# A change to a kernel

A Trainium2 kernel in Tile. Each change is traced through the code before it is run; then its result is given, and at the end why.

## The inputs

From the reference program:

~~~python
D_MODEL = 1024
BATCH = 1
SEQ = 512
DEPTH = 1
SSD_EXPAND = 2
SSD_D_INNER = SSD_EXPAND * D_MODEL
SSD_HEAD_DIM = 64
SSD_N_HEADS = SSD_D_INNER // SSD_HEAD_DIM
SSD_N_GROUPS = 4
SSD_D_STATE = 128
SSD_CONV = 4
SSD_CHUNK = 128
SSD_CONV_DIM = SSD_D_INNER + 2 * SSD_N_GROUPS * SSD_D_STATE
ATT_HEAD_DIM = 64
ATT_N_HEADS = D_MODEL // ATT_HEAD_DIM
ATT_N_KV = 4
ATT_WINDOW = 128
ATT_BLOCK = 128
ATT_SCALE = ATT_HEAD_DIM ** -0.5
ROPE_THETA = 500000.0
ROPE_DIM = ATT_HEAD_DIM // 4
MOE_N_GROUPS = 8
MOE_EXPERTS_PER_GROUP = 8
MOE_N_EXPERTS = MOE_N_GROUPS * MOE_EXPERTS_PER_GROUP
MOE_TOP_K = 2
MOE_D_FF = 256
MOE_BLOCK = 128
RMS_EPS = 1e-6
COL_Z = SSD_D_INNER
COL_XBC = SSD_CONV_DIM
COL_DT = SSD_N_HEADS
COL_Q = ATT_N_HEADS * ATT_HEAD_DIM
COL_K = ATT_N_KV * ATT_HEAD_DIM
COL_V = ATT_N_KV * ATT_HEAD_DIM
COL_GATE = D_MODEL
IN_COLS = COL_Z + COL_XBC + COL_DT + COL_Q + COL_K + COL_V + 2 * COL_GATE
DEPTH_2 = 2
N_META = 16
BLOCK_Q = 128
SB_HEADS = 16
EPS = 1e-6
def setup_inputs(seed=0):
    out = dict(first_inputs(seed))
    for name, value in second_inputs(seed + 1).items():
        if name != "x":
            out[name + "_2"] = value
    return out
def setup_inputs(seed=0):
    import zlib
    import numpy as np
    out = dict(_drawn_inputs(seed))
    spreads = {}
    factors = {'ssd_norm_g': 2.845,
     'q_norm_g': 8.0,
     'k_norm_g': 7.701,
     'sinks': 64.0,
     'b_router_group': 4.063,
     'b_router_expert': 4.328,
     'kv_norm_g_2': 2.823,
     'kv_k_norm_g_2': 6.59,
     'b_norm_g_2': 5.737,
     'b_q_norm_g_2': 5.703,
     'b_subln_g_2': 3.027}
    for name, (base, spread) in spreads.items():
        noise = np.random.default_rng([zlib.crc32(name.encode()), seed]).standard_normal(out[name].shape)
        drawn = base * np.exp(spread * noise) if base else spread * noise
        out[name] = __import__('jax').numpy.asarray(drawn.astype(out[name].dtype))
    for name, factor in factors.items():
        out[name] = (out[name] * factor).astype(out[name].dtype)
    return out
~~~

## The kernel

This version passes the check below. Parts that the changes do not touch are left out, as marked.

~~~python
import math
from contextlib import ExitStack, contextmanager
import numpy as np
import concourse.bass as bass
import concourse.tile as tile
from concourse import mybir
F32 = mybir.dt.float32
F32R = mybir.dt.float32r
BF16 = mybir.dt.bfloat16
I32 = mybir.dt.int32
AF = mybir.ActivationFunctionType
ALU = mybir.AluOpType
AX = mybir.AxisListType
# ... lines 14 to 18 left out
T2 = 528
EPS = 1e-6
NEG = -1.0e30
C_ID, C_TRI, C_SWA, C_DIFF, C_SBM, C_SBL, C_LT, C_IOTA = 0, 128, 256, 512, 640, 768, 896, 1024
# ... lines 23 to 55 left out
class K:
    def __init__(self, ctx, tc, I, O):
        self.ctx, self.tc, self.nc, self.I, self.O = ctx, tc, tc.nc, I, O
# ... lines 59 to 70 left out
        self.ident = self.c[:, C_ID:C_ID + 128]
# ... lines 72 to 80 left out
    NS, slot = 44, 516
    CAP, GE = 48, 5
    NRAW, NSPL = 3, 2
    mn = 0
    def S(self, dt=F32, name="s"):
        return self.act.tile([128, self.slot], dt, tag="s", bufs=self.NS, name=name)
# ... lines 87 to 90 left out
    def P(self, tag="m", bufs=6, name="pm"):
        return self.ps.tile([128, 512], F32, tag=tag, bufs=bufs, name=name)
    def pin(self, ins):
        return self.tc.keep_in_program_order(ins)
# ... lines 95 to 103 left out
    def PD(self):
        self.pd_n += 1
        if (0, self.pd_n % 3 == 0, self.pd_n % 4)[self.wide]:
            return self.P(name="pd")
        return self.P(tag="d", bufs=2, name="pd")
# ... lines 109 to 113 left out
    def load_split(self, src, w, K=8, g=None):
        *_, W = self.split_steps(self.load(src, w), w, K, g)
        return W
    def split_steps(self, raw, w, K=8, g=None):
# ... lines 118 to 130 left out
        self.units = units
# ... lines 132 to 152 left out
        W, p = self.unit
        for _ in p:
# ... lines 155 to 171 left out
    def mm3(self, out, ah, al, bh, bl, K=8, start=True, stop=True):
        for _ in self.mm3s(out, ah, al, bh, bl, K, K, start, stop):
            pass
    def mm3s(self, out, ah, al, bh, bl, K, step, start=True, stop=True):
# ... lines 176 to 183 left out
    def mm(self, *a, **kw):
        self.nc.tensor.matmul(*a, **kw)
    @contextmanager
    def in_order(self, *engines):
        nc, pin = self.nc, self.pin
# ... lines 189 to 200 left out
    def evac(self, out, in_, scale=None):
        self.evac_n += 1
        if not self.evac_n % 2:
            self.nc.scalar.activation(out, in_, AF.Copy, scale=1.0 if scale is None else scale)
        elif scale is None:
            self.nc.vector.tensor_copy(out, in_)
        else:
            self.nc.vector.tensor_scalar(out, in_, scale, None, op0=ALU.mult)
    def rsqrt(self, out, ss, scale, n, name="rs", rows=128):
        nc = self.nc
        w, bufs = (8, 4) if n <= 8 else (80, 2)
# ... lines 212 to 220 left out
        self.nc.gpsimd.dma_start(t, bass.AP(tensor=src.tensor, offset=src.offset, ap=[[0, 128], [1, w]]))
# ... lines 222 to 245 left out
        nc, tc, I = self.nc, self.tc, self.I
# ... lines 247 to 320 left out
        acc = [[None] * 2 for _ in range(4)]
# ... lines 322 to 348 left out
        for _ in self.ssd_out(3, self.last_norm, acc):
# ... lines 350 to 381 left out
        nc, sm, I = self.nc, self.sm, self.I
# ... lines 383 to 405 left out
        rows = slice(t * 128, (t + 1) * 128)
# ... lines 407 to 417 left out
    def h2_split(self, N, t0, t1):
        nc = self.nc
        for t in range(t0, t1):
            for h in N["h2"][t]:
                hi, lo = self.X("h2h"), self.X("h2l")
# ... lines 423 to 450 left out
        nc.vector.tensor_reduce(m, v, axis=AX.X, op=ALU.max)
        nc.vector.tensor_tensor(ix, v, bc(m), op=ALU.is_equal)
        nc.vector.scalar_tensor_tensor(ix, ix, -float(n), io, op0=ALU.mult, op1=ALU.add)
        nc.vector.tensor_reduce(f, ix, axis=AX.X, op=ALU.min)
        nc.vector.tensor_tensor(oh, ix, bc(f), op=ALU.is_equal)
        return m, oh, f
    def router(self):
        nc, pool, rt, CAP = self.nc, self.mt, self.rt, self.CAP
        lg = self.lg
        V = nc.vector
        T = lambda shape, name, dt=F32: rt.tile(shape, dt, name=name)
        K = lambda shape, name, dt=F32: pool.tile(shape, dt, name=name)
# ... lines 463 to 471 left out
        V.tensor_reduce(el, el4, axis=AX.X, op=ALU.add)
        v1, oh1, f1 = self.first_max(el, 8, "a")
        el2 = T([128, 4, 8], "el2")
        V.scalar_tensor_tensor(el2, oh1, NEG, el, op0=ALU.mult, op1=ALU.add)
        v2, oh2, f2 = self.first_max(el2, 8, "b")
        oh = T([128, 4, 8], "oh12")
        V.tensor_tensor(oh, oh1, oh2, op=ALU.add)
# ... lines 479 to 483 left out
        pp, pc = self.P(), self.P()
# ... lines 485 to 499 left out
        jk = lambda: self.mp.tile([128, 512], F32, tag="lo", bufs=2, name="jk").rearrange("p (k t e) -> p k t e", k=2, t=4)
# ... lines 501 to 506 left out
        eid, rank, slot = T([128, 8], "eid"), K([128, 8], "rank"), K([128, 8], "slot")
        self.slot_of = slot
# ... lines 509 to 513 left out
        V.tensor_scalar(slot, rank, float(CAP), 8192.0, op0=ALU.is_ge, op1=ALU.mult)
        V.tensor_tensor(eid, eid, rank, op=ALU.add)
        V.tensor_tensor(slot, slot, eid, op=ALU.add)
        slots = K([128, 8, 16], "slots")
        self.slots = [slots[:, 4 * k:4 * k + 4] for k in range(2)]
        V.scalar_tensor_tensor(slots, self.iota[:, 0:16].unsqueeze(1).to_broadcast([128, 8, 16]), -float(CAP * self.GE), bc(slot, 16, 8), op0=ALU.mult, op1=ALU.add)
        yield
        V = self.PV
# ... lines 522 to 531 left out
        pw = self.P()
        for i, (A, B) in enumerate(ab):
            self.pin(nc.tensor.matmul(pw[0:64 + CAP, 0:64], lhsT=A, rhs=B, start=i == 0, stop=i == 7))
        self.idx = K([64 + CAP, 64], "idx", I32)
# ... lines 536 to 543 left out
        V.tensor_reduce(pg, e, axis=AX.X, op=ALU.add)
        V.reciprocal(pg, pg)
        V.tensor_scalar(s, e2, 1.0, None, op0=ALU.add)
        V.reciprocal(s, s)
        gw = self.gw = [K([128, 4], "gw0"), K([128, 4], "gw1")]
        V.tensor_tensor(gw[0], s, pg, op=ALU.mult)
        V.tensor_tensor(gw[1], gw[0], e2, op=ALU.mult)
    def slot_rows(self, out, v, f):
        V = self.PV
        V.tensor_scalar(f, v, 0.0, 1.0e6, op0=ALU.is_equal, op1=ALU.mult)
        V.scalar_tensor_tensor(f, f, self.half[0:64 + self.CAP], v, op0=ALU.add, op1=ALU.add)
        V.tensor_copy(out, f)
    def moe(self):
        nc, tc, I, CAP = self.nc, self.tc, self.I, self.CAP
        V = nc.vector
        pool = tc.tile_pool
        with pool(name="mt", bufs=1) as self.mt, pool(name="mr", bufs=1) as self.mr, pool(name="mp", bufs=1) as self.mp:
            cs = self.mt.tile([128, NALL - NCONST], F32, name="iota")
            nc.sync.dma_start(cs, I["consts"][:, NCONST:])
# ... lines 563 to 568 stand in the diff
            self.xgs = [self.mp.tile([128, 8, GE, CAP], F32, tag="xg", bufs=2, name="xg") for _ in range(2)]
            self.sgs = [self.mp.tile([128, 256], F32, tag="sg", bufs=2, name="sg") for _ in range(2)]
            self.ys = [self.mp.tile([128, 512], F32, tag="ys", bufs=3, name="ys") for _ in range(3)]
            for x in self.sgs + self.ys:
# ... lines 573 to 590 left out
            for e in range(64):
# ... lines 592 to 616 left out
                if e == 1:
                    self.full = nc.values_load(self.mxi[0:1, 0:1], min_val=0, max_val=512,
# ... lines 619 to 625 stand in the diff
                    mt = self.mp.tile([16, 1024], F32, tag="perm", bufs=2, name="meta")
                    nc.sync.dma_start(mt, I["meta"])
                if e == 59:
# ... lines 629 to 631 left out
                    hT = [self.hp.tile([128, T2], F32, tag="h", bufs=8, name="hT") for _ in range(8)]
# ... lines 633 to 641 left out
                    x2 = [self.cb.tile([128, 2048], F32, name="x2a"), self.st_tile("wl")]
                    x2 = [x2[t // 2][:, t % 2 * 1024:t % 2 * 1024 + 1024] for t in range(4)]
                    for t in range(4):
                        nc.sync.dma_start(x2[t], self.x2_d[t * 128:(t + 1) * 128])
                if e == 60:
                    pm = self.P()
                    for k in range(8):
                        self.pin(nc.tensor.transpose(pm[:, k * 16:(k + 1) * 16], mt[:, k * 128:(k + 1) * 128], self.ident[0:16, 0:16]))
                    for k in range(8):
                        nc.scalar.activation(hT[k][:, 0:16], pm[:, k * 16:(k + 1) * 16], AF.Copy)
                    self.last_rows()
                if e == 61:
                    ys = []
                    for t in range(4):
# ... lines 656 to 663 stand in the diff
                            for k in range(2):
                                V.scalar_tensor_tensor(x2[t][:, c], ys[t][:, 1024 * k + 512 * i:1024 * k + 512 * i + 512], self.gw[k][:, t:t + 1], x2[t][:, c],
# ... lines 666 to 675 left out
    def a_units(self):
        W = self.I["a_w_o"]
        return [(self.I["a_w_qkv"][i + hg], 2048, 8) for hg in range(4) for i in (0, 4, 8)] + [(W[u][:, :1280], 1280, 5) for u in range(4)] \
            + [(W[u][:, 1280:], 768, 3) for u in range(4)]
# ... lines 680 to 707 stand in the diff
        wd = [self.moe_raw(e + x, 2) for x in range(2)]
        for m in range(2):
            p = self.P()
            for f in range(2):
                for x in range(2):
                    self.pin(nc.tensor.matmul(p[64 * x:64 * x + 64, :], lhsT=hz[j][:, x, f], rhs=wd[x][:, 1024 * f + 512 * m:1024 * f + 512 * m + 512],
                                              start=f == 0, stop=f == 1))
            c = slice(512 * m, 512 * m + 512)
            self.split_to(self.ysp[j][:, 0, c], self.ysp[j][:, 1, c], p, self.last_w[:, j:j + 1])
# ... lines 717 to 733 left out
    def group(self, g):
        nc, CAP, GE = self.nc, self.CAP, self.GE
        V = self.PV
        perm = self.mp.tile([128, 4, 256], F32R, tag="perm", bufs=2, name="perm")
# ... lines 738 to 741 left out
        V = nc.vector
        xg = self.xgs[g % 2]
        def rows(k, p):
            p3 = p.rearrange("p (k c) -> p k c", k=2)[:, :, 0:CAP * GE]
            self.evac(xg[:, k:k + 2].rearrange("p k e c -> p k (e c)"), p3)
        if not g:
            for k0 in (0, 4):
                pp = [self.P() for _ in range(2)]
# ... lines 750 to 767 left out
    def overflow(self):
        nc, tc, I, CAP = self.nc, self.tc, self.I, self.CAP
        NB, NM = 1024 // CAP + 1, 511 // CAP + 1
        V = nc.vector
        pa, tab, ph, pq, py, po = [self.P() for _ in range(6)]
        w = self.mp.tile([128, 4, 256], F32R, tag="perm", bufs=2, name="ow").rearrange("p a b -> p (a b)").bitcast(F32)
        hid = self.mp.tile([128, 256], F32, tag="lo", bufs=2, name="ohid")[0:CAP]
        hT = self.mp.tile([128, 2 * CAP], F32, tag="hT", bufs=2, name="ohT")
        idx = self.c[:, C_IOTA:C_IOTA + 64]
        S = 64 + CAP
        with tc.If(self.full > CAP):
            with tc.tile_pool(name="ov", bufs=1, side="right") as ov:
                T = lambda shape, name, dt=F32: ov.tile(shape, dt, name=name)
# ... lines 781 to 803 left out
                for k in range(2):
                    m, bp, pp = T([128, 4], f"om{k}"), T([128, 4], f"obp{k}"), T([128, 4], f"opp{k}")
# ... lines 806 to 821 left out
                rows = T([S, NB], "orow", I32)
# ... lines 823 to 828 left out
                with tc.For_i(0, n, 1) as i:
                    ex = nc.values_load(ebi[0:1, bass.ds(i, 1)], engines=[ET.SP], min_val=0, max_val=63,
                                        skip_runtime_bounds_check_because="an expert's number")
                    rc = ov.tile([S, 1], I32, name="orc")
                    V.tensor_copy(rc, rows[:, bass.ds(i, 1)])
                    perm = [ov.tile([128, CAP], F32, tag="opm", bufs=4, name="opm") for _ in range(4)]
# ... lines 835 to 849 left out
                    for j in range(2):
                        for k in range(8):
                            if k % 4 == 0:
                                nc.sync.dma_start(w, I["w_moe"][bass.ds(ex, 1), j, :, 256 * k:256 * k + 1024].rearrange("o p c -> (o p) c"))
                            nc.tensor.matmul(ph[0:CAP, 256 * j:256 * j + 256], lhsT=xt[:, k * CAP:(k + 1) * CAP], rhs=w[:, k % 4 * 256:k % 4 * 256 + 256],
                                             start=k == 0, stop=k == 7)
                    nc.scalar.activation(hid, ph[0:CAP, 0:256], AF.Silu)
                    V.tensor_tensor(hid, hid, ph[0:CAP, 256:512], op=ALU.mult)
                    for f in range(2):
                        nc.tensor.transpose(pq[:, f * CAP:(f + 1) * CAP], hid[:, f * 128:(f + 1) * 128], self.ident[0:CAP, 0:CAP])
                    V.tensor_copy(hT, pq[:, :2 * CAP])
                    for f in range(2):
                        nc.sync.dma_start(w, I["w_moe"][bass.ds(ex, 1), 2, :, 1024 * f:1024 * f + 1024].rearrange("o p c -> (o p) c"))
                        for m in range(2):
                            nc.tensor.matmul(py[64 * m:64 * m + CAP, :], lhsT=hT[:, f * CAP:(f + 1) * CAP], rhs=w[:, 512 * m:512 * m + 512], start=f == 0, stop=f == 1)
# ... lines 865 to 873 stand in the diff
        return self.ring[self.mn % len(self.ring)] if self.mn < 171 else ("mr", self.NMP)
    def moe_load(self, n):
        for _ in range(n):
            e, j = self.morder.pop(0)
            raw = self.moe_tile()
            self.pin(self.nc.sync.dma_start(raw, self.I["w_moe"][e, j]))
# ... lines 880 to 884 left out
    def moe_raw(self, e, j):
        while (e, j) not in self.mw:
            self.moe_load(1)
        return self.mw.pop((e, j))
# ... lines 889 to 893 left out
    def expert_l(self, e, p):
        CAP = self.CAP
        sg = self.sgs[e % 2]
        lo = self.mp.tile([128, 256], F32, tag="lo", bufs=2, name="lo")[64:64 + CAP]
# ... lines 898 to 900 left out
    def expert_t(self, sg, hz=None):
        nc, CAP = self.nc, self.CAP
        pt = self.P()
        for f in range(2):
            self.pin(nc.tensor.transpose(pt[:, f * 128:f * 128 + 128], sg[:, f * 128:(f + 1) * 128], self.ident))
        if hz is not None:
            self.evac(hz[:, :, 0:CAP], pt[:, 0:256].rearrange("p (f c) -> p f c", f=2)[:, :, 0:CAP])
            return
        hT = self.mp.tile([128, 2 * CAP], F32, tag="hT", bufs=2, name="hT")
        self.evac(hT.rearrange("p (f c) -> p f c", f=2), pt[:, 0:256].rearrange("p (f c) -> p f c", f=2)[:, :, 0:CAP])
        return hT
    def expert_d(self, hT, e):
        nc, CAP = self.nc, self.CAP
        wd = self.moe_raw(e, 2)
        py = self.P()
        for f in range(2):
            for m in range(2):
                self.pin(nc.tensor.matmul(py[64 * m:64 * m + CAP, :], lhsT=hT[:, f * CAP:(f + 1) * CAP],
                                          rhs=wd[:, 1024 * f + 512 * m:1024 * f + 512 * m + 512], start=f == 0, stop=f == 1))
# ... lines 920 to 926 stand in the diff
        self.PV.tensor_copy(pf, posi)
# ... lines 928 to 984 left out
        at = self.S(name="acT")
# ... lines 986 to 990 left out
        V = nc.vector
# ... lines 992 to 1018 left out
        S = []
# ... lines 1020 to 1038 left out
    def swa_qk(self, dq, kd, kv, qc, kc, out):
        nc = self.nc
        V = nc.vector
# ... lines 1042 to 1047 left out
        ks, kl = [self.S(F32R, name=x)[:, :512] for x in ("ks", "kl")]
        self.split_to(ks, kl, p, kc)
        yield
        qs = []
        for j in (2 * kv, 2 * kv + 1):
            p = turn(lambda t: dq[t][j // 4][:, j % 4 * 128:(j % 4 + 1) * 128])
            for par in range(2):
                s = self.S(F32R, name="qs")[:, :512]
                a, o = slice(64 * par, 64 * par + 64), slice(64 - 64 * par, 128 - 64 * par)
                nc.scalar.activation(s[a], p[a], AF.Copy, scale=qc[a])
                V.scalar_tensor_tensor(s[o], p[a], qc[a], s[a].bitcast(F32), op0=ALU.mult, op1=ALU.subtract)
                qs.append(s)
            yield
        out += [ks, kl, qs]
    def swa_scores(self, S, kv, n, mask, snk):
# ... lines 1063 to 1065 left out
        x0 = max(n - 1, 0) * 128
        qs = slice(n * 128, (n + 1) * 128)
        ks, kl, qq = S
        pp = []
# ... lines 1070 to 1081 stand in the diff
        for par in range(2):
            s = self.S(name="sc")
            sv = s[:, :512].rearrange("p (i k) -> p i k", i=2)
            pv = pp[par].rearrange("p (i k) -> p i k", i=2)
            for i in range(2):
                nc.vector.tensor_tensor_reduce(sv[:, i, :nk], pv[:, i, :nk], mask[:, k0:], 1.0, NEG, op0=ALU.add, op1=ALU.max, accum_out=mx[:, par * 2 + i:par * 2 + i + 1])
# ... lines 1088 to 1093 left out
        nc.vector.tensor_tensor(es.rearrange("p (a i) -> p a i", a=2), sk, mx2, op=ALU.subtract)
        nc.vector.tensor_scalar(nm, mx, -1.0, None, op0=ALU.mult)
        nc.scalar.activation(es, es, AF.Exp)
        for par in range(2):
# ... lines 1098 to 1102 left out
        for par in range(2):
# ... lines 1104 to 1107 left out
    def swa_turn(self, kv, n, sc):
        nc = self.nc
        w = []
        for hf in range(2 if n else 1):
            pt = self.P()
            for j in range(4):
                par, i = j // 2, j % 2
# ... lines 1115 to 1118 left out
    def swa_values(self, dq, kv, n, w):
        nc = self.nc
        qs = slice(n * 128, (n + 1) * 128)
# ... lines 1122 to 1135 left out
    def dense_x(self, conv, u0, u1, W=()):
# ... lines 1137 to 1180 left out
    def dense_g(self):
        nc = self.nc
        gate_d = self.gate_d
        for which in range(2):
            for n in range(4):
                wh, wl = self.load_split(self.I["w_gate_in"][4 * which + n], 2048)
                for t in range(4):
                    ts = slice(t * 128, (t + 1) * 128)
# ... lines 1189 to 1195 left out
    def attn_out(self, ya):
# ... lines 1197 to 1209 left out
        for n in range(4):
            wh, wl = self.load_split(self.I["w_attn_out"][n], 2048)
            for t in range(4):
# ... lines 1213 to 1216 left out
                ts = slice(t * 128, (t + 1) * 128)
# ... lines 1218 to 1222 left out
    def ssd_out(self, g, st, acc):
        nc = self.nc
        yh, yl, rg = st["yh"], st["yl"], st["rg"]
        for n in range(2):
# ... lines 1227 to 1229 left out
            for t in range(4):
                ts = slice(t * 128, (t + 1) * 128)
# ... lines 1232 to 1251 left out
        V = self.PV
# ... lines 1253 to 1266 left out
        V = nc.vector
# ... lines 1268 to 1403 left out
        py = self.P()
# ... lines 1405 to 1446 left out
    def ssd_rms(self, st):
        nc, sm = self.nc, self.sm
        sq = st.pop("sq")
# ... lines 1450 to 1456 left out
    def block2(self, hT):
        pool = self.tc.tile_pool
        with pool(name="cp2", bufs=1) as self.cp, pool(name="sm2", bufs=1) as self.sm, \
                pool(name="actx", bufs=1) as self.actx, pool(name="act2", bufs=1) as self.act:
# ... lines 1461 to 1467 stand in the diff
        with self.tc.tile_pool(name="la", bufs=1) as self.la:
# ... lines 1469 to 1474 left out
    def norm_begin(self, g, d=None, cols=(0, T2)):
        return {"g": g, "d": d, "xs": ([], []), "acc": [None, None], "cols": slice(*cols)}
# ... lines 1477 to 1497 left out
    def norm_end(self, N, tiles, row=True):
        nc, sm = self.nc, self.sm
        V = nc.vector
        c = N["cols"]
        acc = N["acc"][0]
        V.tensor_tensor(acc[:, c], acc[:, c], N["acc"][1][:, c], op=ALU.add)
# ... lines 1504 to 1518 left out
        rc = sm.tile([128, 5], F32, tag="rmrc", bufs=2, name="rmrc")[:, :n]
# ... lines 1520 to 1541 left out
    def proj_tok(self, *a):
        for _ in self.proj_tok_s(*a):
            pass
# ... lines 1545 to 1549 left out
        for x, _ in enumerate(self.mm3s(p[0:b - a, :256], lambda k: xh[k][:, a:b], lambda k: xl[k][:, a:b], lambda k: wh[:, k], lambda k: wl[:, k], 8, 4)):
# ... lines 1551 to 1554 left out
    def layer_a(self, hT, g, g1):
        V = self.nc.vector
# ... lines 1557 to 1564 left out
        def late():
            r["k"], r["c"] = self.norm_end(N, self.KB)
# ... lines 1567 to 1572 stand in the diff
        heads = [(hg, j) for hg in range(4) for j in range(4)]
        with self.in_order("tensor"):
# ... lines 1575 to 1632 left out
        V = self.nc.vector
# ... lines 1634 to 1649 left out
    def qkv(self, hg, xs, r, out, late=None):
        for nm, base in (("q", 0), ("k", 4)):
            W = self.take()
            out[nm] = []
            for i in range(2):
                t = self.H8(nm + "T")
                out[nm].append(t)
                def done(s, p):
                    if r:
                        self.nc.vector.tensor_tensor(t[:, s[0]:s[1]], p, r[nm][:, s[0]:s[1]], op=ALU.mult)
                    else:
                        self.evac(t[:, s[0]:s[1]], p)
# ... lines 1662 to 1667 left out
        W = self.take()
        v = [self.S(F32R, name="v")[:, :512].rearrange("p (h x d) -> p x h d", h=4, x=2) for _ in self.KB]
        rc = r["c"]
        for b, tl in enumerate(self.KB):
            n = tl[1] - tl[0]
            def done(p):
                h, l = [v[b][0:n, x] for x in range(2)]
                self.split_to(h, l, p.rearrange("p (h d) -> p h d", h=4), rc[0:n, b:b + 1])
            self.proj_tok(W, xs, tl, done)
            self.tick()
# ... lines 1678 to 1691 stand in the diff
        yield
        nc.scalar.activation(ks[a], k[a], AF.Copy)
        nc.scalar.activation(ks[o], k[a], AF.Copy)
        nc.gpsimd.tensor_tensor(kl[a], k[a], ks[a].bitcast(F32), op=ALU.subtract)
    def zero_tail(self, i):
        if i == 0:
            w = [self.la.tile([128, 512], F32R, tag="w", bufs=2, name=x) for x in ("wzh", "wzl")]
# ... lines 1699 to 1703 left out
    def sb_steps(self, sets, heads, need, begin):
# ... lines 1705 to 1718 left out
        while s < 3 * len(heads) or any(x >= s for x in todo):
# ... lines 1720 to 1722 left out
            if t < len(heads):
# ... lines 1724 to 1734 left out
                if j == 0 and i == 1:
                    at(s, 0.5, self.sb_scores_last, S)
                    at(s + LW, 3, self.sb_weights, S, "last")
# ... lines 1738 to 1740 left out
            for _, _, f, a in sorted(todo.pop(s, []), key=lambda x: x[:2]):
# ... lines 1742 to 1746 left out
                next(more, None)
# ... lines 1748 to 1754 stand in the diff
        at = []
        for i in tiles:
# ... lines 1757 to 1763 stand in the diff
        z = self.S(name="zs")
# ... lines 1765 to 1767 left out
        self.evac(z[:, 0:x], p[:, 0:x])
        self.sb_soft(S, (j, tiles[0]), z, c, at)
    def sb_soft(self, S, key, z, n, at):
# ... lines 1771 to 1773 left out
        nc.vector.tensor_scalar(d[:, :n], z[:, :n], 40.0, 0.0, op0=ALU.subtract, op1=ALU.max)
# ... lines 1775 to 1779 left out
        z, t, d, n, at = S.pop(("z", key))
# ... lines 1781 to 1789 left out
        return bass.AP(tensor=x.tensor, offset=x.offset + s * (n - 1), ap=ap[:-1] + [[-s, n]])
# ... lines 1791 to 1804 left out
    def sb_turn(self, S, j, i):
        p = self.P()
        T = lambda c, w, k: self.nc.tensor.transpose(p[:, 128 * c:128 * c + 128], w[:, 128 * k:128 * k + 128], self.ident)
# ... lines 1808 to 1899 left out
    def mlp(self, hT, N, layer):
        nc, I = self.nc, self.I
        V = nc.vector
        last = layer == 1
# ... lines 1904 to 1910 left out
        for c in range(4):
            hid = ([], [])
            for u in range(4):
                W = self.load_split(I["mlp_w_in"][layer, 4 * c + u], 2048)
                for i in range(2):
# ... lines 1916 to 1919 left out
                    def done(s, p):
                        a, b = s[0] - off, s[1] - off
                        nc.scalar.activation(r[:, a:b], p, AF.Relu)
                        V.scalar_tensor_tensor(r[:, a:b], p, 0.0, r[:, a:b], op0=ALU.max, op1=ALU.mult)
# ... lines 1924 to 1926 left out
                if c == 0 and u == 1:
                    rb, rc = self.norm_end(N, tl, not last)
                    del N
                    if last:
                        V.tensor_tensor(rc, rc, rc, op=ALU.mult)
                    else:
# ... lines 1933 to 1935 left out
                        acc = [self.S(name="acc") for _ in range(8)]
                if last and c == 0 and u == 2:
                    acc = [[self.S(name="acc")[:, :512] for _ in range(2)] for _ in range(4)]
                    for t, (a, b) in enumerate(tl):
                        for i in range(2):
                            p = self.P()
                            for k in range(4):
                                nc.tensor.transpose(p[:, k * 128:(k + 1) * 128], hT[4 * i + k][:, a:b], self.ident)
                            self.evac(acc[t][i], p)
# ... lines 1945 to 1959 stand in the diff
                        d, h = acc[k], hT[k]
                        def done(s, p):
                            x = slice(*s)
                            if c == 0:
                                self.evac(d[:, x], p)
                            elif c < 3:
                                V.tensor_tensor(d[:, x], p, d[:, x], op=ALU.add)
                            else:
                                V.tensor_tensor(d[:, x], p, r2[:, x], op=ALU.mult)
                        for _ in self.proj_T(W, hid, i, spans, done):
# ... lines 1970 to 1979 left out
    def layer_b(self, N, bg, kvg, g1):
        nc, I = self.nc, self.I
        V = nc.vector
# ... lines 1983 to 2019 left out
        def need(g):
            while g in fills:
                self.rest([fills.pop(0)])
# ... lines 2023 to 2025 left out
            yield from self.out_proj(I["b_w_o"], 0, 4, oh, ol, ho, ((0, 256), (256, 512)), 16)
# ... lines 2027 to 2032 stand in the diff
            qk = {0: self.diff_split(qT[0], kT[0])}
            qT[0] = kT[0] = None
            yield 2
            def step():
                h, i, w = todo.pop(0)
# ... lines 2038 to 2042 left out
            def norm():
                if outs and next(outs[0], 1):
                    outs.pop(0)
                    if len(oh) == 4:
                        fills.append(out_early())
            for h in range(8):
                if h == 4:
                    need(names[2])
                if h not in qk:
                    qk[h] = self.diff_split(qT[h], kT[h])
                    qT[h] = kT[h] = None
                for i in range(4):
                    todo.append((h, i, self.diff_scores(h, i, *qk[h], lam)))
                    if i == 1 and h not in (3, 7):
                        qk[h + 1] = self.diff_split(qT[h + 1], kT[h + 1])
                        qT[h + 1] = kT[h + 1] = None
                    yield 1.5 if h < 4 else 0.6
                    norm()
# ... lines 2061 to 2066 stand in the diff
                norm()
            while outs:
# ... lines 2069 to 2074 left out
        N = self.norm_begin(g1, cols=(16, T2))
# ... lines 2076 to 2078 left out
    def v_tok(self, u, xs, r, vt, g):
        V = self.nc.vector
        rc = r["c"]
        W = self.load_split(self.I["kv_w"][4 + u], 2048, g=g)
        for b, tl in enumerate(self.XT):
# ... lines 2084 to 2086 left out
            def done(p):
                V.tensor_scalar(vt[b][u // 2][0:n, (u % 2) * 256:(u % 2) * 256 + 256], p, rc[0:n, b:b + 1], None, op0=ALU.mult)
            yield from self.proj_tok_s(W, xs, tl, done)
    def lam_cols(self):
        nc, sm, I = self.nc, self.sm, self.I
        V = nc.vector
# ... lines 2093 to 2098 left out
        V.tensor_reduce(s, pr, axis=AX.X, op=ALU.add)
# ... lines 2100 to 2102 left out
        V.tensor_scalar(lam, lam, init, None, op0=ALU.add)
# ... lines 2104 to 2106 left out
    def qk_proj(self, wsrc, half, xs, tiles, tk, g, prep, late=None):
        for b in tiles:
            tk.append(self.S(name="tk")[:, :512])
        tiles = list(tiles)
        for u in range(2):
            W = self.load_split(wsrc[2 * half + u], 2048, g=g)
            for b, tl in enumerate(tiles):
                n = tl[1] - tl[0]
                def done(p):
                    self.evac(tk[b][0:n, u * 256:u * 256 + 256], p)
# ... lines 2117 to 2121 left out
    def qk_prep(self, tk, tiles, half, r, gain, outT, rc0, shift):
        nc, sm = self.nc, self.sm
        V = nc.vector
# ... lines 2125 to 2132 left out
        for b, tl in enumerate(tiles):
# ... lines 2134 to 2140 left out
            V.tensor_reduce(ss, sq.rearrange("p (h d) -> p h d", d=64), axis=AX.X, op=ALU.add)
            rs = sm.tile([128, 8], F32, tag="qrs", bufs=4, name="drs")[0:n]
            self.rsqrt(rs, ss, r["c2"][0:n, x:x + 1], 8, rows=n)
# ... lines 2144 to 2149 left out
            turn(b)
            yield 1
# ... lines 2152 to 2166 stand in the diff
        L = 16 + 128 * (i + 1)
        spans = [(0, L)] if L <= 512 else [(0, 256), (256, L)]
# ... lines 2169 to 2173 left out
        dd = sm.tile([128, 2], F32, tag="ddd", bufs=3, name="ddd")
        ps = {}
# ... lines 2176 to 2185 stand in the diff
                    V.tensor_tensor(p[:, b - a - 128:b - a], p[:, b - a - 128:b - a], mask, op=ALU.add)
                V.tensor_reduce(mx[:, m, x:x + 1], p[:, :b - a], axis=AX.X, op=ALU.max)
        if ns == 2:
            V.tensor_reduce(nm, mx, axis=AX.X, op=ALU.max, negate=True)
# ... lines 2190 to 2192 left out
        for m in range(2):
            for x, (a, b) in enumerate(spans):
                nc.scalar.activation(pr[m][:, a:b], ps[m, x][:, :b - a], AF.Exp, bias=nm[:, m:m + 1], accum_out=ds[:, m, x:x + 1])
        if ns == 2:
            V.tensor_reduce(dd, ds, axis=AX.X, op=ALU.add)
# ... lines 2198 to 2204 left out
    def diff_T(self, h, i, w):
# ... lines 2206 to 2209 left out
        qs = slice(i * 128, (i + 1) * 128)
# ... lines 2211 to 2219 left out
        V = nc.vector
# ... lines 2221 to 2240 left out
        V.scalar_tensor_tensor(r, t, 1.5, r, op0=ALU.add, op1=ALU.mult)
# ... lines 2242 to 2249 left out
def units(w, width=256):
    K, N = w.shape
    return np.ascontiguousarray(
        w.reshape(K // 128, 128, N // width, width).transpose(2, 1, 0, 3)).reshape(N // width, 128, -1)
def layout(i):
# ... lines 2255 to 2298 left out
    a["a_w_qkv"] = units(f("a_w_qkv_2")[0])
    a["a_w_o"] = units(f("a_w_o_2")[0])
    a["kv_w"] = units(f("kv_w_2"))
    a["kv_k_g"] = f("kv_k_norm_g_2").reshape(128)
    a["b_w_q"] = units(f("b_w_q_2")[0])
    a["b_q_g"] = f("b_q_norm_g_2").reshape(128)
    a["b_lambda"] = f("b_lambda_2").reshape(256)
# ... lines 2306 to 2312 stand in the diff
        k = K(ctx, tc, I, O)
# ... lines 2314 to 2327 left out
~~~

## The check

Each version is built for the chip and then run in the instruction-level simulator with its race detector on. The run must end, and the outputs must be finite and agree with the reference within bounds. A version can fail by a data race, a semaphore race, a deadlock, NaN or inf, wrong values, a read of memory that it has not written, or a refusal by the build. The simulator fills memory that was never written with NaN and refuses most reads of bytes that still belong to an earlier tile. Tile gives a tile its slot at its first write; tiles of one tag take their slots in the order in which the code first writes them, while other ready work may be reordered; a deadlock over slots is found when the kernel is built.

## Change 1, to the kernel above

~~~diff
--- before.py
+++ after.py
@@ -563,6 +563,7 @@
             self.iota, self.slotc, self.half = cs[:, 0:256], cs[:, C_SLOT - NCONST:C_SLOT - NCONST + 128], cs[:, C_HALF - NCONST:C_HALF - NCONST + 1]
             self.lastc = cs[:, C_LAST - NCONST:C_LAST - NCONST + 256]
             self.moe_load(len(self.ring) - 3)
+            self.scattered = []
             self.y_d = self.dr.tile([2048, 512], F32, name="y_d")
             GE = self.GE
             NG = -(-64 // GE)
@@ -619,7 +620,7 @@
                                                skip_runtime_bounds_check_because="a token goes to an expert once at most")
                 if e == 2:
                     for j in range(60, 64):
-                        self.scatter(self.ys[2], self.idx[:, j:j + 1])
+                        self.scatter(self.ys[2], self.idx[:, j:j + 1], 1)
                 if e == 4:
                     self.overflow()
                 if e == 56:
@@ -656,8 +657,9 @@
                         ys.append(self.st_tile(("raw", "raw", "wh", "raw")[t]))
                         if t == 0:
                             self.ahead(self.a_units())
-                        nc.sync.dma_start(ys[t].rearrange("p (k c) -> p k c", k=2),
-                                          self.y_d.rearrange("(k t p h) c -> t p k (h c)", k=2, t=4, h=2)[t])
+                        y = nc.sync.dma_start(ys[t].rearrange("p (k c) -> p k c", k=2),
+                                              self.y_d.rearrange("(k t p h) c -> t p k (h c)", k=2, t=4, h=2)[t])
+                        self.after(y, self.scattered)
                     for t in range(4):
                         for i in range(2):
                             c = slice(512 * i, 512 * i + 512)
@@ -680,28 +682,19 @@
     def last_rows(self):
         nc = self.nc
         V = self.PV
-        Q = []
-        for k in range(2):
-            Q.append(self.mp.tile([128, 4, 256], F32, tag="perm", bufs=2, name="lastq"))
-            for t in range(4):
-                V.tensor_scalar(Q[k][:, t], self.lastc, self.slot_of[:, 4 * k + t:4 * k + t + 1], None, op0=ALU.is_equal)
-        pp = [self.P() for _ in range(2)]
-        pw = self.P()
-        for j in range(2):
-            c = slice(128 * j, 128 * j + 128)
-            for t in range(4):
-                for k in range(2):
-                    self.pin(nc.tensor.matmul(pp[j][:, 128 * t:128 * t + 128], lhsT=Q[k][:, t, c], rhs=self.ident, start=t == 0 and k == 0, stop=t == 3 and k == 1, skip_group_check=True))
-        for j in range(2):
-            c = slice(128 * j, 128 * j + 128)
-            for t in range(4):
-                for k in range(2):
-                    self.pin(nc.tensor.matmul(pw[:, j:j + 1], lhsT=Q[k][:, t, c], rhs=self.gw[k][:, t:t + 1], start=t == 0 and k == 0, stop=t == 3 and k == 1))
+        Q, Q1 = [self.mp.tile([128, 4, 256], F32, tag="perm", bufs=2, name="lastq") for _ in range(2)]
+        for t in range(4):
+            for k, x in enumerate((Q, Q1)):
+                V.tensor_scalar(x[:, t], self.lastc, self.slot_of[:, 4 * k + t:4 * k + t + 1], self.gw[k][:, t:t + 1], op0=ALU.is_equal, op1=ALU.mult)
+            V.tensor_tensor(Q[:, t], Q[:, t], Q1[:, t], op=ALU.add)
         self.last_w = self.mt.tile([128, 2], F32, name="lastw")
-        nc.vector.tensor_copy(self.last_w, pw[:, 0:2])
         self.last_p = self.mp.tile([128, 2, 512], F32R, tag="perm", bufs=2, name="lastp")
         for j in range(2):
-            self.evac(self.last_p[:, j], pp[j])
+            p = self.P()
+            for t in range(4):
+                self.pin(nc.tensor.transpose(p[:, 128 * t:128 * t + 128], Q[:, t, 128 * j:128 * j + 128], self.ident))
+            V.tensor_reduce(self.last_w[:, j:j + 1], p, axis=AX.X, op=ALU.add)
+            V.tensor_scalar(self.last_p[:, j], p, 0.0, None, op0=ALU.is_gt)
     def expert_pair(self, hz, j):
         nc = self.nc
         e = 60 + 2 * j
@@ -865,9 +858,18 @@
                     for m in range(2):
                         V.tensor_copy(y[64 * m:64 * m + CAP], py[64 * m:64 * m + CAP])
                     self.scatter(y, rc)
-    def scatter(self, y, rows):
-        self.nc.gpsimd.indirect_dma_start(out=self.y_d[:, :], out_offset=bass.IndirectOffsetOnAxis(ap=rows, axis=0), in_=y[0:64 + self.CAP], in_offset=None,
-                                          bounds_check=2047, oob_is_err=False)
+    def after(self, ins, others):
+        for x in others:
+            self.tc.add_manual_dep(ins.ins, x.ins.name, mybir.DependencyInfo(mybir.DependencyClass.Sync, mybir.DependencyReason.DATA), reason="rows")
+    def scatter(self, y, rows, free=0):
+        x = self.nc.gpsimd.indirect_dma_start(out=self.y_d[:, :], out_offset=bass.IndirectOffsetOnAxis(ap=rows, axis=0), in_=y[0:64 + self.CAP], in_offset=None,
+                                              bounds_check=2047, oob_is_err=False)
+        if free:
+            for o in self.scattered:
+                self.tc.declare_no_dep(x.ins, o.ins, reason="the rows of two blocks are disjoint")
+            if len(self.scattered) > 3:
+                self.after(x, [self.scattered.pop(0)])
+            self.scattered.append(x)
     NMP = 7
     ring = [("raw", 3)] * 3 + [("wh", 2), ("wl", 2)] * 2 + [("mr", NMP)] * NMP
     def next_ring(self):
@@ -920,7 +922,7 @@
         y = self.ys[e % 3]
         nc.scalar.activation(y[0:CAP], py[0:CAP], AF.Copy)
         nc.vector.tensor_copy(y[64:64 + CAP], py[64:64 + CAP])
-        self.scatter(y, self.idx[:, e:e + 1])
+        self.scatter(y, self.idx[:, e:e + 1], 1)
     def sincos(self, posi):
         nc, sm = self.nc, self.sm
         pf = sm.tile([128, 4], F32, name="posf")
@@ -1070,12 +1072,11 @@
         for par in range(2):
             p = self.P()
             pp.append(p)
-            a = slice(64 * par, 64 * par + 64)
             for i in range(2):
                 q = qq[2 * i + par]
                 o = p[:, i * 256:i * 256 + 256]
                 nc.tensor.matmul(o, lhsT=q[:, qs], rhs=ks[:, x0:x0 + 256], start=True, stop=False)
-                nc.tensor.matmul(o, lhsT=q[a, qs], rhs=kl[a, x0:x0 + 256], start=False, stop=True)
+                nc.tensor.matmul(o, lhsT=q[:, qs], rhs=kl[:, x0:x0 + 256], start=False, stop=True)
         sc = []
         mx = sm.tile([128, 4], F32, tag="mx", bufs=3, name="mx")
         sums = sm.tile([128, 4], F32, tag="sums", bufs=3, name="sums")
@@ -1461,7 +1462,7 @@
             self.NS, self.slot = 48 - self.NX, 528
             self.block2_body(hT)
     H = ((0, 256), (256, 528))
-    HX = ((16, 272), (272, 528))
+    HX = ((16, 528),)
     def block2_body(self, hT):
         nc, I = self.nc, self.I
         gcol = {n: self.small(I[n], [128, 8], n) for n in ("kv_norm_g", "b_norm_g", "mlp_g0", "mlp_g1")}
@@ -1567,6 +1568,7 @@
             r["q"] = self.S(name="rq")
             V.tensor_scalar(r["q"], r["k"], 0.125, None, op0=ALU.mult)
         sets = [{"late": False} for _ in range(4)]
+        self.klz = self.kl_tiles([self.la.tile([128, T2], F32R, tag="kl", bufs=2, name="klz") for _ in range(2)])
         self.rest([self.qkv(0, xs, r, sets[0], late)])
         del hT, N
         ho = {}
@@ -1678,14 +1680,16 @@
             if b == 4:
                 out["v"] = v
             yield 1
+    def kl_tiles(self, kl):
+        for i, t in enumerate(kl):
+            self.nc.gpsimd.memset(t[64 - 64 * (i % 2):128 - 64 * (i % 2)].bitcast(F32), 0.0)
+        return kl
     def sb_split(self, S, j):
         nc = self.nc
         a, o = slice(64 * (j % 2), 64 * (j % 2) + 64), slice(64 - 64 * (j % 2), 128 - 64 * (j % 2))
         q, k = S["q"][j // 2], S["k"][j // 2]
-        qs, ks = [self.la.tile([128, T2], F32R, tag="qk", bufs=7, name=x) for x in ("qs", "ks")]
-        if j % 2 == 0:
-            S["kl"] = self.la.tile([128, T2], F32R, tag="qk", bufs=7, name="kl")
-        kl = S["kl"]
+        qs, ks = [self.la.tile([128, T2], F32R, tag="qk", bufs=6, name=x) for x in ("qs", "ks")]
+        kl = self.klz[j % 2]
         S["qk", j] = qs, ks, kl
         nc.scalar.activation(qs[a], q[a], AF.Copy)
         nc.gpsimd.tensor_tensor(qs[o], q[a], qs[a].bitcast(F32), op=ALU.subtract)
@@ -1748,7 +1752,6 @@
             yield 1
             s += 1
     def sb_scores(self, S, j, tiles):
-        lo = 64 * (j % 2)
         qs, ks, kl = S["qk", j]
         p = self.P()
         c = 0
@@ -1757,7 +1760,7 @@
             n, m = 128 * (i + 1), max(128 * (i + 1), 256)
             q = slice(128 * i, 128 * i + 128)
             self.mm(p[:, c:c + m], lhsT=qs[:, q], rhs=ks[:, 0:m], start=True, stop=False)
-            self.mm(p[:, c:c + m], lhsT=qs[lo:lo + 64, q], rhs=kl[lo:lo + 64, 0:m], start=False, stop=True)
+            self.mm(p[:, c:c + m], lhsT=qs[:, q], rhs=kl[:, 0:m], start=False, stop=True)
             at.append((c, c + n))
             c += n
         x = 128 * tiles[-1] if len(tiles) == 1 else 128
@@ -1945,15 +1948,20 @@
             if c == 3:
                 del xs
             for u in range(4):
-                W = self.load_split(I["mlp_w_out"][layer, 4 * c + u], 2048)
+                W = self.load_split(I["mlp_w_out"][layer, 4 * c + u], 2048, 4 if last else 8)
                 if last:
+                    n, x = divmod(u, 2)
+                    if not x:
+                        out = [self.PD() for _ in range(4)]
                     for t in range(4):
-                        d = acc[t][u // 2][:, (u % 2) * 256:(u % 2) * 256 + 256]
-                        def done(p):
-                            V.scalar_tensor_tensor(d, p, rc[:, t:t + 1], d, op0=ALU.mult, op1=ALU.add)
-                        self.proj_tok(W, hid, (128 * t, 128 * t + 128), done)
-                        if c == 3 and u % 2:
-                            nc.sync.dma_start(self.O[128 * t:128 * t + 128, 512 * (u // 2):512 * (u // 2) + 512], acc[t][u // 2])
+                        ts = slice(128 * t, 128 * t + 128)
+                        self.mm3(out[t], lambda k: hid[0][4 * x + k][:, ts], lambda k: hid[1][4 * x + k][:, ts], lambda k: W[0][:, k], lambda k: W[1][:, k],
+                                 K=4, start=not x, stop=x == 1)
+                        if x:
+                            d = acc[t][n]
+                            V.scalar_tensor_tensor(d, out[t], rc[:, t:t + 1], d, op0=ALU.mult, op1=ALU.add)
+                            if c == 3:
+                                nc.sync.dma_start(self.O[128 * t:128 * t + 128, 512 * n:512 * n + 512], d)
                 else:
                     for i in range(2):
                         k = 2 * u + i
@@ -2027,6 +2035,7 @@
         def attn():
             todo, outs = [], []
             spare = []
+            self.klz = self.kl_tiles([self.S(F32R, name="klz") for _ in range(4)])
             for _ in range(1):
                 raw = self.st.tile([128, 2112], F32R, tag="raw", bufs=self.NRAW, name="ohl").rearrange("p (a c) -> p a c", a=4)[:, :, :512]
                 spare += [(raw[:, 2 * i], raw[:, 2 * i + 1]) for i in range(2)]
@@ -2061,6 +2070,7 @@
                     if len(todo) > 3:
                         step()
                 del qk[h]
+            self.klz = None
             while todo:
                 step()
                 yield 1.5
@@ -2152,15 +2162,17 @@
     def diff_split(self, q, k):
         nc = self.nc
         qs, ks = [[self.S(F32R, name=x) for _ in range(2)] for x in ("dqs", "dks")]
-        kl = self.S(F32R, name="dkl")
+        self.kln += 2
+        kl = self.klz[self.kln % 4:self.kln % 4 + 2]
         for m in range(2):
             a, o = slice(64 * m, 64 * m + 64), slice(64 - 64 * m, 128 - 64 * m)
             nc.scalar.activation(qs[m][a, :512], q[a], AF.Copy)
             nc.gpsimd.tensor_tensor(qs[m][o, :512], q[a], qs[m][a, :512].bitcast(F32), op=ALU.subtract)
             nc.scalar.activation(ks[m][a], k[a], AF.Copy)
             nc.scalar.activation(ks[m][o], k[a], AF.Copy)
-            nc.gpsimd.tensor_tensor(kl[a], k[a], ks[m][a].bitcast(F32), op=ALU.subtract)
+            nc.gpsimd.tensor_tensor(kl[m][a], k[a], ks[m][a].bitcast(F32), op=ALU.subtract)
         return qs, ks, kl
+    kln = 0
     def diff_scores(self, h, i, qs, ks, kl, lam):
         nc, sm = self.nc, self.sm
         V = nc.vector
@@ -2176,10 +2188,9 @@
         for x, (a, b) in enumerate(spans):
             e = max(b, a + 256)
             for m in range(2):
-                lo = 64 * m
                 p = ps[m, x] = self.P()
                 self.mm(p[:, :e - a], lhsT=qs[m][:, i * 128:(i + 1) * 128], rhs=ks[m][:, a:e], start=True, stop=False)
-                self.mm(p[:, :e - a], lhsT=qs[m][lo:lo + 64, i * 128:(i + 1) * 128], rhs=kl[lo:lo + 64, a:e], start=False, stop=True)
+                self.mm(p[:, :e - a], lhsT=qs[m][:, i * 128:(i + 1) * 128], rhs=kl[m][:, a:e], start=False, stop=True)
             for m in range(2):
                 p = ps[m, x]
                 if b == L:
@@ -2306,7 +2317,9 @@
     a["b_subln_g"] = f("b_subln_g_2").reshape(128, 1)
     a["b_w_o"] = units(f("b_w_o_2")[0])
     a["mlp_w_in"] = np.stack([units(f("mlp_w_in_2")[j]) for j in range(2)])
-    a["mlp_w_out"] = np.stack([np.concatenate([units(f("mlp_w_out_2")[j, 1024 * c:1024 * c + 1024]) for c in range(4)]) for j in range(2)])
+    wo = f("mlp_w_out_2")
+    a["mlp_w_out"] = np.stack([np.concatenate([units(wo[0, 1024 * c:1024 * c + 1024]) for c in range(4)]),
+                               np.stack([units(wo[1, 1024 * c + 512 * x:1024 * c + 512 * x + 512], 512)[n] for c in range(4) for n in range(2) for x in range(2)])])
     return a
 def build(nc, I, O):
     with tile.TileContext(nc, schedule_with_timeline_sim=True) as tc, ExitStack() as ctx:
~~~

### Trace

1. The hunks, in order:
   - `moe` gains the list `self.scattered`.
   - The e == 2 scatters pass `1`.
   - The `y_d` read gets manual edges from `self.scattered`.
   - `last_rows` is rewritten: tag "perm" (2 bufs), PSUM tag "m", `last_w`, `last_p`.
   - `after` is new, and `scatter` may declare no dependency. `expert_d`'s tail passes `1`.
   - `swa_scores` contracts 128 partitions in place of 64.
   - `HX` becomes one span of 512.
   - `layer_a` gets two `klz` tiles, and tag "qk" goes from 7 to 6. `sb_split` and `sb_scores` use them.
   - The last-layer `mlp` output uses four PSUM tiles from `PD`.
   - `attn`, `diff_split` and `diff_scores` use four `klz` tiles of tag "s".
   - The host layout of `mlp_w_out` changes for layer 1.

2. Scatter order. Does the read at e == 61 wait for every scatter? Before an append, `len(self.scattered) > 3` pops the oldest and makes x wait on it.
   - Scatters 0 to 3 append freely. Scatter 4 pops 0 and waits on it, scatter 5 waits on 1, and so on. The list always ends with the last four.
   - The read takes edges from those four, and each follows its predecessor four back, so every scatter is covered.
   - The popped element also had `declare_no_dep` first, with the explicit Sync edge added afterwards. How the builder weighs the two is not printed.
   - A second chain exists. `y = self.ys[e % 3]` is rewritten by `nc.scalar.activation(y[0:CAP], ...)`, which must follow the scatter that read it three experts earlier. The printed buffers therefore bound the flight as well.

3. Do two scatters touch the same bytes? Each index column belongs to one expert. `slot_rows` sends a zero entry to 1.0e6, above `bounds_check=2047`, so empty rows are dropped. A valid row names one (k, token, half), and a token's k-th choice goes to one expert. Columns 60 to 63 at e == 2 belong to experts that `expert_pair` handles, so no other free scatter names them. The DMA page of the Trainium skill says DMAs on one queue are not ordered and that repeated destinations lose data; disjoint rows avoid both. The overflow scatter passes no `free`, so its tracked edges stay.

4. `last_rows` values. Per t, `Q[:, t]` = (lastc == slot of k=0) * gw0, `Q1` is the same for k=1, and their sum goes into Q. A token's two slots differ, so a cell never adds two hits.
   - Transposing `Q[:, t, 128 * j:128 * j + 128]` puts slots on partitions and tokens t*128 onward in columns: 4 * 128 = 512 fp32, one bank.
   - The row sum is the weight of the slot's only token, as `pw` gave before.
   - `is_gt` 0.0 restores the 0/1 matrix if gw > 0. gw0 is a product of reciprocals, and gw1 multiplies by `e2`, which would have to underflow to break this. Nothing printed makes the spread that large.

5. `last_rows` slots and engines. "perm" has two slots: the meta tile dies at its transposes before this call, and Q and Q1 take both. `last_p` is first written after Q1's last add, so Q and `last_p` hold the two. No cycle.
   - The new reads of PSUM go through `V = self.PV`, while the removed line used `nc.vector.tensor_copy` on `pw`. If PV were GpSimd this would be illegal, since the PSUM page of the Trainium skill gives GpSimd no access.
   - PV's definition is left out. It is used for `reciprocal`, `tensor_reduce` and `scalar_tensor_tensor` in `router`, and it is a separate name although `nc.gpsimd` is written out elsewhere. That reads as a program-ordered vector handle. It stays an open risk, not a finding.

6. `swa_scores`. Is the other half of `kl` written and finite? `self.split_to(ks, kl, p, kc)` fills all 128 partitions. The old code read `kl[a]` for par 0 and for par 1, so both halves carry the same key's low part. q's halves are written by `s[a]` and `s[o]`. The product gains qlo*klo, a more exact score.

7. `sb_split`. `kl_tiles` at i=0 zeroes 64:128, at i=1 0:64; `sb_split` writes `kl[a]` with a = 0:64 for even j and 64:128 for odd j. All 128 rows are defined, and zero times finite q low parts adds nothing. Heads j and j+2 share a tile, so could j+2's split come in the code before j's last scores?
   - The order in `sb_steps` is left out.
   - Three live heads would have needed 6 slots plus two kl, 8 against the former 7, so the old count points to at most one head ahead.
   - Within program order Tile then orders write after read.
   - Space: la gains 2 * 2112 and loses 2112 bytes; the total cannot be formed.

8. `diff_split`. kln runs 2, 4, 6, giving `klz[2:4]`, `klz[0:2]`, `klz[2:4]`. Head h+1 is split at i == 1 of h into the other pair. Head h+2 is split at i == 1 of h+1, after all four `diff_scores` of h are in the code. Zero halves: index parity equals m in both pairs. Columns reach 528 at i = 3, and the slot is 528 wide. Tag "s" holds four fixed tiles in place of up to two kl, net two more of `48 - self.NX`; the other lives are left out.

9. `mlp` output and layout.
   - Host: `units(512 rows, 512)` gives (2, 128, 2048); the order c, n, x matches `divmod(u, 2)`, and rows 1024c + 512x match `hid[4 * x + k]`. Sixteen blocks, the same shape as layer 0, so `np.stack` fits.
   - Trip c=0: u=0 starts four groups, u=1 stops them and adds 512 columns into `acc[t][0]`; u=2,3 do `acc[t][1]`. At c=3, columns 512n are stored.
   - Each out tile is its own bank, so no `start` clears another group.

10. Do four open `PD` tiles fit? With wide == 2, four consecutive counts hold one multiple of 4: three "m" and one "d", so two batches use exactly 6 + 2 banks. With wide == 0 all four would fall on two "d" slots, but the unpinned matmuls of out[0] at x=1 need only the next W, so the scheduler could still run them. The setting is left out; the 6:2 ratio fits the first case.

11. `HX`. One span of 512 fills a bank exactly and is the largest moving operand. In `done`, a and b become 0 and 512, inside the slot. Users that would index `HX[1]` are not printed.

12. Weighing. No printed line yields a certain fault. The riskiest new access is the unordered scatters into `y_d`, closed by disjoint rows and by `self.after(x, [self.scattered.pop(0)])` with the read's four edges. What remains is a slot deadlock on "s" or "d", la space, and the engine behind PV. The forecast is a pass.

Verdict before the run: it passes the check (chance of passing: 71 in 100).

### Result

The version passed the check. It also gave the right result on a Trainium2 chip.

## Why change 1 passed

A near version deadlocked:

~~~text
DeadlockException: Deadlock detected!
Tile lastq_11676 (needed by I-11678, InstTensorScalarPtr from kernel.py::101) is waiting for a slot of tag 'perm' of pool 'mp' (bufs=2); all of that tag's slots are held by meta_11615, perm_11265.
If the tiles on a line above must be live at the same time, raise bufs= for their tag or give some of them another tag.
  line 2339, in kernel: build(nc, aps, out)
  line 2326, in build: with tile.TileContext(nc, schedule_with_timeline_sim=True) as tc, ExitStack() as ctx:
~~~

From that version to this one:

~~~diff
--- before.py
+++ after.py
@@ -645,6 +645,4 @@
                     for t in range(4):
                         nc.sync.dma_start(x2[t], self.x2_d[t * 128:(t + 1) * 128])
-                if e == 57:
-                    self.last_rows()
                 if e == 60:
                     pm = self.P()
@@ -653,4 +651,5 @@
                     for k in range(8):
                         nc.scalar.activation(hT[k][:, 0:16], pm[:, k * 16:(k + 1) * 16], AF.Copy)
+                    self.last_rows()
                 if e == 61:
                     ys = []
~~~

The place most easily broken is tag "perm", which has `bufs=2`. The rewritten `last_rows` needs both slots together: `Q` and `Q1` are both live until `V.tensor_tensor(Q[:, t], Q[:, t], Q1[:, t], op=ALU.add)`. The `meta` tile shares that tag from e == 56 until its transposes at e == 60.

In the passing version those pinned transposes come before `self.last_rows()` in the same e == 60 block. `meta` can then give up its slot without waiting on anything in `last_rows`.

The near version called `last_rows` at e == 57. The message has lastq_11676, needed by I-11678, waiting while meta_11615 and perm_11265 hold both slots.

The code shows a cycle through `meta`. The `last_rows` transposes are pinned and need both lastq tiles; the transposes that free `meta` are pinned on the same engine and come later. The message does not say why perm_11265, likely the last group's tile, was still held. The only differing lines are the place of the call.

The rule comes from the check's text and the message: tiles of one tag are first written in code order, and Tile finds a slot deadlock while building. That near version gave no program for a chip.

The trace in hindsight. Step 5 decided it: "meta tile dies at its transposes before this call" is the order the near version lacked. It left out the group's perm tile, and step 12 ranked the scatters as riskiest and named slot deadlocks only on "s" or "d".

Step 5 also says PV is used for "`scalar_tensor_tensor` in `router`"; both printed ones there precede `V = self.PV`, and the printed PV use stands in `slot_rows`.

Step 8 says "Head h+1 is split at i == 1 of h"; `h not in (3, 7)` excepts h = 3, so head 4 is split when its own turn begins. The conclusion stands.

The result settles, for this version, PV's legality on PSUM, `la` space, and the "s" and `PD` slots. Steps 7 and 10 guessed from slot counts, their deciding lines being left out.

To carry over. When a rewritten helper needs every slot of a shared tag at once, check that each earlier tile of that tag has its last pinned reader before the call, not after it.
